# A change to a kernel

A Trainium2 kernel in raw Bass. Each change is traced through the code before it is run; then its result is given, and at the end why.

## The inputs

From the reference program:

~~~python
D_MODEL = 1024
BATCH = 1
SEQ = 512
DEPTH = 2
GRID_W = 64
CHUNK = 128
EPS = 1e-6
MIX_WIDTH = D_MODEL
RET_HEADS = 8
RET_DH = (MIX_WIDTH // 2) // RET_HEADS
RET_WIDTH = RET_HEADS * RET_DH
ROPE_BASE = 10000.0
NA_HEADS = 8
NA_DH = (MIX_WIDTH // 2) // NA_HEADS
NA_WIDTH = NA_HEADS * NA_DH
NA_WIN_R = 8
NA_WIN_C = 16
NA_QBLK = 16
AB_IN_DIM = 4 * RET_WIDTH + 3 * NA_WIDTH
SSD_INNER = 2 * D_MODEL
SSD_HEADDIM = 64
SSD_HEADS = SSD_INNER // SSD_HEADDIM
SSD_GROUPS = 4
SSD_HPG = SSD_HEADS // SSD_GROUPS
SSD_STATE = 128
SSD_CONV = 5
SSD_XBC = SSD_INNER + 2 * SSD_GROUPS * SSD_STATE
SSD_IN_DIM = SSD_INNER + SSD_XBC + 2 * SSD_HEADS
FFN_DIM = 2816
FFN_CONV = 3
N_EVEN = (DEPTH + 1) // 2
N_ODD = DEPTH // 2
CHUNK_2 = 64
N_MIXERS = 4
N_A = len(range(0, DEPTH, N_MIXERS))
N_B = len(range(1, DEPTH, N_MIXERS))
N_C = len(range(2, DEPTH, N_MIXERS))
N_D = len(range(3, DEPTH, N_MIXERS))
Q_BLOCK = 128
MLA_HEADS = 16
MLA_NOPE = 64
MLA_ROPE = 32
MLA_V = 64
def setup_inputs(seed=0):
    out = dict(first_inputs(seed))
    for name, value in second_inputs(seed + 1).items():
        if name != "x":
            out[name + "_2"] = value
    return out
def setup_inputs(seed=0):
    import zlib
    import numpy as np
    out = dict(_drawn_inputs(seed))
    spreads = {}
    factors = {'c_conv_b': 2.952,
     'norm_mix_2': 6.07,
     'norm_ffn_2': 3.682,
     'mla_q_norm_2': 8.0,
     'mla_kv_norm_2': 8.0,
     'mla_q_gain_2': 8.0,
     'mla_k_gain_2': 8.0,
     'mlstm_head_norm_2': 8.0}
    for name, (base, spread) in spreads.items():
        noise = np.random.default_rng([zlib.crc32(name.encode()), seed]).standard_normal(out[name].shape)
        drawn = base * np.exp(spread * noise) if base else spread * noise
        out[name] = __import__('jax').numpy.asarray(drawn.astype(out[name].dtype))
    for name, factor in factors.items():
        out[name] = (out[name] * factor).astype(out[name].dtype)
    return out
~~~

## The kernel

This version passes the check below. Parts that the changes do not touch are left out, as marked.

~~~python
import math
from contextlib import ExitStack
import numpy as np
import concourse.bass as bass
from concourse import mybir
F32 = mybir.dt.float32
F32R = mybir.dt.float32r
ALU = mybir.AluOpType
ACT = mybir.ActivationFunctionType
AX = mybir.AxisListType
P = 128
SEQ = 512
DM = 1024
KT = DM // P
NT = SEQ // P
EPS = 1e-6
HD = 64
# ... lines 18 to 55 left out
TABLES = {"base": [("ident", P), ("ones", P)],
# ... lines 57 to 61 left out
def shape_tables():
# ... lines 63 to 73 left out
    def angles(half, base_row, rows):
        inv = (f(1.0) / (f(10000.0) ** (np.arange(half, dtype=f) / f(half)))).astype(f)
        ang = np.arange(SEQ, dtype=f)[:, None] * inv[None, :]
        cos, sin = np.cos(ang).T.astype(f), np.sin(ang).T.astype(f)
# ... lines 78 to 81 left out
    cos, sin = angles(32, 0, P)
# ... lines 83 to 99 left out
class At:
    def __init__(self, base, r=None, step=4):
        self.base, self.r, self.step = base, r, step
    def __add__(self, k):
        return At(self.base + k, self.r, self.step)
    def half(self):
        return At(self.base // 2, self.r, self.step // 2)
    def quarter(self):
        return At(self.base // 4, self.r, self.step // 4)
    def value(self, mult=1, plus=0):
        b = self.base * mult + plus
        return b if self.r is None else self.r * (self.step * mult) + b
def tiles(eng, lo, hi, group=4):
# ... lines 113 to 120 left out
def build(nc, A, stop=None):
    with ExitStack() as ctx:
        sems = {}
        def sem(name):
            if name not in sems:
                sems[name] = ctx.enter_context(nc.semaphore(name))
            return sems[name]
# ... lines 128 to 144 left out
        mT, m_at = place("mT", KT * SEQ)
        rstd, _ = place("rstd", SEQ)
        sq, _ = place("sq", 2 * SEQ)
# ... lines 148 to 156 left out
        bank = [ctx.enter_context(nc.psum_tensor(f"bank{i}", [P, SEQ], F32)) for i in range(8)]
        def tile(m, lo=0, hi=P):
            if isinstance(m, At):
                if m.r is None:
                    m = m.base
                else:
                    return arena[lo:hi, bass.ds(m.value(SEQ), SEQ)]
            return arena[lo:hi, m * SEQ:(m + 1) * SEQ]
# ... lines 165 to 183 left out
        AB_T = table_map("ab", 28 * SEQ)
# ... lines 185 to 189 left out
        def const(v, lo=0, hi=P):
# ... lines 191 to 199 left out
        act_order, dve_order = ordered("act_order"), ordered("dve_order")
# ... lines 201 to 268 left out
        def act_rsqrt(act, src, dst, scale, eps, done, lo=0, hi=P):
# ... lines 270 to 288 left out
        def act_square(act, m):
            act.activation(mt(m), xt(m), ACT.Square).then_inc(sem("norm_sq"), 1)
# ... lines 291 to 407 left out
        def act_high(act, name, k):
            src, ready, _ = MIXERS[name]
            ready(act, k)
            if k.base >= 2:
                act.wait_ge(sem("w_used"), k.value(1, FIRST[name] - 1))
            c = (k.base % 2) * SEQ
            act.activation(ahi[:, c:c + SEQ], src(k), ACT.Copy).then_inc(sem("a_hi"), 1)
        def dve_low_part(dve, name, k):
            dve.wait_ge(sem("a_hi"), k.value(1, A0[name] + 1))
            c = (k.base % 2) * SEQ
            dve.tensor_tensor(alo[:, c:c + SEQ], MIXERS[name][0](k), ahi[:, c:c + SEQ], ALU.subtract).then_inc(sem("a_lo"), 1)
        def split_at(name, K, k):
            return k.r is not None or {"c_out": 2, "ml_out": 1}.get(name, 0) <= k.base < K - 1
        def act_down(act, name, K, begun):
            b0 = FIRST[name]
            for lo, hi in ((0, 4), (4, K - 2), (K - 2, K)):
                for k in tiles(act, lo, hi):
                    if lo or k.base >= begun:
                        act_high(act, name, k)
                    if split_at(name, K, k):
                        act_split(act, k + (b0 + 2))
        def dve_down(dve, name, K, begun):
            b0 = FIRST[name]
            for lo, hi in ((0, 4), (4, K - 2), (K - 2, K)):
                for k in tiles(dve, lo, hi):
                    if lo or k.base >= begun:
                        dve_low_part(dve, name, k)
# ... lines 435 to 440 left out
        def pe_down(pe, name, K, d, free):
            b0 = FIRST[name]
            order = BANKS_FREED.get(name, (4, 5, 6, 7, 0, 1, 2, 3))
            def part(k, m):
                return pe_product(pe, name, k, m)
            if name in FIRST_ROWS:
                pe_down_first(pe, name)
            last = K - 1 if d < 4 else K - 2
            for lo, hi in ((2, last),) if name in FIRST_ROWS else ((0, 1), (1, last)):
                for k in tiles(pe, lo, hi):
                    pe.wait_ge(sem("a_lo"), k.value(1, A0[name] + 1))
                    pe.wait_ge(sem("w_lo"), k.value(1, b0 + 1))
                    for m in order if lo == 0 else range(KT):
                        if lo == 0:
                            free(pe, m)
                        mm = part(k, m)
                    mm.then_inc(sem("w_used"), 1)
            skew = K - 1 - last
            for s in range(KT + 2 * skew):
# ... lines 460 to 463 left out
                if skew and s < KT:
                    mm = part(At(K - 2), s)
                    if s == KT - 1:
                        mm.then_inc(sem("w_used"), 1)
                if s >= 2 * skew:
                    m = s - 2 * skew
                    part(At(K - 1), m).then_inc(sem("down_done" if m < KT - 1 else "w_used"), 1)
            if d < 4:
                pe_post(pe, d)
        def pe_down_first(pe, name):
            for k, lo, hi in FIRST_ROWS[name]:
# ... lines 475 to 478 left out
                pe_row(pe, name, k, lo, hi)
        def pe_row(pe, name, k, lo, hi):
            if lo == 0:
                pe.wait_ge(sem("a_lo"), A0[name] + k + 1)
                pe.wait_ge(sem("w_lo"), FIRST[name] + k + 1)
            for m in BANKS_FREED[name][lo:hi]:
                if k == 0:
                    MIXERS[name][2](pe, m)
                mm = pe_product(pe, name, At(k), m)
            if hi == KT:
                mm.then_inc(sem("w_used"), 1)
# ... lines 490 to 500 left out
        def act_post(act, name, K, d):
            act_split(act, At(FIRST[name] + K + 1))
            for m in range(KT):
                wait_down(act, name, K, d, m)
                act.activation(post_sq(m), bank[m][:, :], ACT.Square).then_inc(sem("post_sq"), 1)
# ... lines 506 to 519 left out
        def dve_post(dve, name, K, d, g, g0):
# ... lines 521 to 524 left out
            for m in range(1, KT - 1):
                dve.wait_ge(sem("post_sq"), 8 * d + m + 1)
                ins = dve.tensor_tensor(post_sq(0), post_sq(0), post_sq(m), ALU.add)
                if m < KT - 2:
                    dve_order(dve, ins)
# ... lines 530 to 534 left out
            for m in range(KT + 2):
                if m == 0:
                    dve.tensor_tensor(mt(0), mt(0), rstd[:, :], ALU.mult).then_inc(sem("post_unit"), 1)
                    dve.wait_ge(sem("post_unit"), 8 * d + 1)
                    dve.tensor_tensor(xt(0), xt(0), mt(0), ALU.add).then_inc(sem("x_ready"), 1)
# ... lines 540 to 547 left out
        def pool_post(pool, d):
            for m in range(1, KT):
                pool.wait_ge(sem("post_unit"), 8 * d + m + 1)
                pool.tensor_tensor(xt(m), xt(m), mt(m), ALU.add).then_inc(sem("x_ready"), 1)
        def dve_add(dve, name, K, d):
            for m in range(KT + 1):
                if m < KT:
                    wait_down(dve, name, K, d, m)
                    dve.tensor_tensor(xt(m), xt(m), bank[m][:, :], ALU.add).then_inc(sem("x_ready"), 1)
# ... lines 557 to 560 left out
        D_OF = {"ab_out": (0, 8), "down0": (1, 22), "c_out": (2, 16), "down1": (3, 22),
                "mla_o": (4, 8), "mlp_down0": (5, 32), "ml_out": (6, 8), "mlp_down1": (7, 32)}
# ... lines 563 to 567 left out
        def cbuf(m):
            c = (m.base % 4) * SEQ
            return mT[:, c:c + SEQ]
        def ubuf(m):
            c = (4 + m.base % 4) * SEQ
            return mT[:, c:c + SEQ]
        def act_ffn_up(act, f):
            b0 = FIRST[f"up{f}"]
            for lo, hi in ((0, 4), (4, 40), (40, 44)):
                for m in tiles(act, lo, hi):
# ... lines 578 to 581 left out
                    if lo == 40 and m.base >= 42:
                        act_high(act, f"down{f}", At(m.base - 42))
# ... lines 584 to 591 left out
        def dve_ffn_up(dve, f):
            b0 = FIRST[f"up{f}"]
            for lo, hi in ((0, 4), (4, 40), (40, 44)):
                for m in tiles(dve, lo, hi):
# ... lines 596 to 599 left out
                    if lo == 40 and m.base >= 42:
                        dve_low_part(dve, f"down{f}", At(m.base - 42))
# ... lines 602 to 606 left out
                    dve.scalar_tensor_tensor(out=c[:, 1:SEQ], in0=u[:, 0:SEQ - 1], scalar=col("fw", m + 132 * f),
                                             in1=c[:, 1:SEQ], op0=ALU.mult, op1=ALU.add).then_inc(sem("ffn_left"), 1)
                    dve.wait_ge(sem("ffn_left"), m.value(1, 44 * f + 1))
                    dve.scalar_tensor_tensor(out=c[:, 0:SEQ - 1], in0=u[:, 1:SEQ], scalar=col("fw", m + (132 * f + 88)),
                                             in1=c[:, 0:SEQ - 1], op0=ALU.mult, op1=ALU.add).then_inc(sem("ffn_conv"), 1)
# ... lines 612 to 618 left out
        def act_mlp_up(act, f):
            b0 = FIRST[f"mlp_up{f}"]
            for lo, hi in ((0, 4), (4, MLP_TILES - 4), (MLP_TILES - 4, MLP_TILES)):
                for m in tiles(act, lo, hi):
# ... lines 623 to 626 left out
                    if lo == MLP_TILES - 4 and m.base >= MLP_TILES - 2:
                        act_high(act, f"mlp_down{f}", At(m.base - MLP_TILES + 2))
                    act.wait_ge(sem("mlp_relu"), m.value(1, 32 * f + 1))
                    act.activation(tile(m), tile(m), ACT.Square).then_inc(sem("mlp_hidden"), 1)
        def dve_mlp_up(dve, f):
            b0 = FIRST[f"mlp_up{f}"]
            for lo, hi in ((0, 4), (4, MLP_TILES - 4), (MLP_TILES - 4, MLP_TILES)):
                for m in tiles(dve, lo, hi):
# ... lines 635 to 638 left out
                    if lo == MLP_TILES - 4 and m.base >= MLP_TILES - 2:
                        dve_low_part(dve, f"mlp_down{f}", At(m.base - MLP_TILES + 2))
# ... lines 641 to 647 left out
        def dve_softplus(dve, k, y, t, stages=(0, 1, 2, 3)):
# ... lines 649 to 652 left out
            if 1 in stages:
                dve.wait_ge(sem("sp_exp"), k + 1)
                dve.tensor_scalar(w, u, 1.0, None, ALU.add).then_inc(sem("sp_w"), 1)
                dve.wait_ge(sem("sp_w"), 2 * k + 1)
                dve_order(dve, dve.tensor_scalar(c, w, 1.0, None, ALU.subtract))
                dve.tensor_tensor(c, u, c, ALU.subtract).then_inc(sem("sp_w"), 1)
            if 2 in stages:
                dve.wait_ge(sem("sp_w"), 2 * k + 2)
                dve.wait_ge(sem("sp_ln"), 2 * k + 2)
                dve_order(dve, dve.tensor_tensor(c, c, r, ALU.mult))
            if 3 in stages:
                dve_order(dve, dve.tensor_tensor(l, l, c, ALU.add))
                dve.scalar_tensor_tensor(out=y, in0=y, scalar=0.0, in1=l, op0=ALU.max, op1=ALU.add)\
# ... lines 666 to 677 left out
        def pe_scores(pe, n0, items, n, before):
            before(pe, n)
            if n:
                pe.wait_ge(sem("item_max"), n0 + n)
            it = items[n]
            for e in range(2):
                pe.matmul(bank[e][:, 0:it["w"]], it["q"][e], it["k"][e], start=True, stop=True)\
                    .then_inc(sem("item_scored"), 1)
# ... lines 686 to 688 left out
        def pe_softmax(pe, n0, items, soft, turned, turn_banks, first, before, hook, begun, part=None):
            N = len(items)
            lo, hi = part or (0, N + 3)
            def turn(n):
                w = items[n]["w"]
                first(pe, n)
                if n >= 2:
                    pe.wait_ge(sem("item_turned"), n0 + n - 1)
                for e in range(2):
                    pe.wait_ge(sem("item_normed"), 2 * (n0 + n) + e + 1)
                    out, at = turn_at(turn_banks, n, e, w)
                    for c in range(0, w, P):
                        mm = pe.transpose(out[:, at + c:at + c + P], soft(n, e)[:, c:c + P], ident)
                mm.then_inc(sem("item_transposed"), 1)
            def values(n):
                it = items[n]
                w = it["w"]
                pe.wait_ge(sem("item_turned"), n0 + n + 1)
                it["free"](pe)
                for c in range(w // P):
                    for e in range(2):
                        a = e * w + c * P
                        mm = pe.matmul(it["out"][e], it["v"][e][c], turned(n)[:, a:a + P], start=c == 0, stop=c == w // P - 1)
                mm.then_inc(sem("item_valued"), 1)
            for n in range(lo, hi):
                if begun <= n < N:
                    pe_scores(pe, n0, items, n, before)
                if n >= 3:
                    values(n - 3)
                if 0 <= n - 2 < N:
                    turn(n - 2)
                hook(pe, n)
        def act_softmax(act, n0, items, soft, turned, turn_banks, collect, hook, part=None):
            N = len(items)
            lo, hi = part or (0, N + 3)
            for n in range(lo, hi):
                if n >= 3:
                    collect(act, n - 3)
                if 0 <= n - 2 < N:
                    m = n - 2
                    w = items[m]["w"]
                    act.wait_ge(sem("item_transposed"), n0 + m + 1)
                    if m >= 2:
                        act.wait_ge(sem("item_valued"), n0 + m - 1)
                    if 2 * w <= SEQ:
                        ins = act.activation(turned(m)[:, 0:2 * w], bank[turn_banks(m)[0]][:, 0:2 * w], ACT.Copy)
                    else:
                        for e in range(2):
                            ins = act.activation(turned(m)[:, e * w:e * w + w], bank[turn_banks(m)[e]][:, 0:w], ACT.Copy)
                    ins.then_inc(sem("item_turned"), 1)
                if n < N:
                    w = items[n]["w"]
                    act.wait_ge(sem("item_max"), n0 + n + 1)
                    for e in range(2):
                        act.activation(soft(n, e)[:, 0:w], soft(n, e)[:, 0:w], ACT.Exp, bias=stat(0, n, e),
                                       scale=items[n]["scale"][e], accum_out=stat(1, n, e)).then_inc(sem("item_exp"), 1)
                hook(act, n)
        def dve_softmax(dve, n0, items, soft, ready, hook, part=None):
            N = len(items)
            lo, hi = part or (0, N + 1)
            for n in range(lo, hi):
                if n < N:
                    it = items[n]
                    w = it["w"]
                    ready(dve, n)
                    if n >= 3:
                        dve.wait_ge(sem("item_transposed"), n0 + n - 2)
                    for e in range(2):
                        dve.wait_ge(sem("item_scored"), 2 * (n0 + n) + e + 1)
                        dve_order(dve, dve.tensor_tensor_reduce(out=soft(n, e)[:, 0:w], in0=bank[e][:, 0:w], in1=it["bias"][e],
                                                                scale=1.0, scalar=NEG, op0=ALU.add, op1=ALU.max,
                                                                accum_out=stat(2, n, e)))
                    if it["minus"] is None:
                        dve.tensor_scalar(stat(0, n, 0, 2), stat(2, n, 0, 2), -1.0, None, ALU.mult).then_inc(sem("item_max"), 1)
                    else:
                        dve.tensor_tensor(stat(0, n, 0, 2), stat(2, n, 0, 2), it["minus"], ALU.mult).then_inc(sem("item_max"), 1)
                if n >= 1:
                    m = n - 1
                    w = items[m]["w"]
                    dve.wait_ge(sem("item_exp"), 2 * (n0 + m) + 2)
                    dve_order(dve, dve.reciprocal(stat(3, m, 0, 2), stat(1, m, 0, 2)))
                    for e in range(2):
                        dve.tensor_scalar(soft(m, e)[:, 0:w], soft(m, e)[:, 0:w], stat(3, m, e), None, ALU.mult)\
                            .then_inc(sem("item_normed"), 1)
                hook(dve, n)
# ... lines 774 to 776 left out
        RV, RG, NQ, NK, NV = 8, 12, 16, 20, 24
# ... lines 778 to 781 left out
        ab = {n: arena[:, a:a + w] for (n, w), a in zip(TABLES["ab"], [AB_T[n] for n, _ in TABLES["ab"]])}
        AB_FREE = NA_BIAS + NA_HEADS * RPB_READ
        def ret_table(h):
            w = WIDE - 1
            if h // 2 % 2 == 0:
                return mT[:, 2304 + h % 2 * w:2304 + (h % 2 + 1) * w]
            return over_hn[:, 3072 + 7 * SEQ:3072 + 7 * SEQ + w] if h % 2 == 0 else arena[:, AB_FREE:AB_FREE + w]
        def ret_arg(h):
            return mT[:, 2048 + h % 2 * P:2048 + (h % 2 + 1) * P]
        def ret_probs(s, e):
            a = (s % 2 * 2 + e) * SEQ
            return mT[:, a:a + SEQ]
# ... lines 794 to 800 stand in the diff
        def na_turn_banks(n):
            return (2 + n % 2,)
        def na_table(h, v):
            a = (h // 2 % 2 * 2 + h % 2) * 768 + v * 256
            return over_hn[:, a:a + 256]
        def act_ab_up(act):
            for lo, hi in ((0, 4), (4, 12), (12, 16), (16, 20), (20, 28)):
                for m in tiles(act, lo, hi):
# ... lines 809 to 814 left out
                    if lo == 12:
                        act.wait_ge(sem("ab_read"), m.value(1, 1))
# ... lines 817 to 825 left out
        def dve_ab_up(dve):
            for lo, hi in ((0, 4), (4, 16), (16, 20), (20, 28)):
                for m in tiles(dve, lo, hi) if lo < 20 else map(At, range(lo, hi)):
# ... lines 829 to 832 left out
                    if lo < 16:
                        dve_scaled(dve, "ab_in", m, 0, tile(m), "ab_read")
                    else:
                        dve_scaled(dve, "ab_in", m, 0, tile(m).rearrange("p (c r) -> p r c", r=ROWS), "ab_read",
                                   HD ** -0.5 if lo == 16 else None, "p (r c) -> p r c")
                    if lo == 0 and m.base == 3:
# ... lines 839 to 851 stand in the diff
            for j in range(4):
                mm = pe.transpose(bank[6 + i % 2][:, j * P:(j + 1) * P],
                                  tile((RV if i < 4 else NV) + j)[:, at:at + P], ident)
            mm.then_inc(sem("v_banked"), 1)
        def act_turn_values(act, lo, hi):
            for i in range(lo, hi):
# ... lines 858 to 869 stand in the diff
                dve.wait_ge(sem("ab_read"), 8)
            t = mT[:, (2 + n % 2) * SEQ:(3 + n % 2) * SEQ]
            dve.wait_ge(sem("rot_turned"), n + 1)
# ... lines 873 to 892 stand in the diff
                pe.wait_ge(sem("ret_probs"), 2 * s + 2)
                if s == 0:
                    pe.wait_ge(sem("v_turned"), 4)
                if t == 0 and j >= 2:
                    pe.wait_ge(sem("ret_out"), j - 1)
                for e in range(2):
                    lo, hi = rows(e)
                    c = t * SEQ + (2 * j + e) * HD
                    mm = pe.matmul(bank[2 + j % 2][lo:hi, :], vs_ret[:, c:c + HD], ret_probs(s, e), start=t == 0, stop=t == 3)
                mm.then_inc(sem("ret_valued"), 1)
# ... lines 903 to 914 stand in the diff
            dve_order(dve, dve.tensor_scalar(lg, lg, -1.0, None, ALU.mult))
            dve_softplus(dve, 0, lg, [over_a[:, i * 16:(i + 1) * 16] for i in range(5)])
            dve.tensor_scalar(stats[:, 20:28], lg[:, 0:8], -1.0, None, ALU.mult).then_inc(sem("ret_arg"), 1)
        def dve_ret_arg(dve, h):
# ... lines 919 to 922 left out
            mid = ab["dist"][:, 384:512]
            dve_order(dve, dve.tensor_scalar(ret_arg(h), mid, col("lgam", 8 + h), -1.0, ALU.mult, ALU.mult))
            dve.scalar_tensor_tensor(out=ret_arg(h), in0=mid, scalar=col("lgam", h), in1=ret_arg(h),
                                     op0=ALU.mult, op1=ALU.max).then_inc(sem("ret_arg"), 1)
        def act_ret_table(act, h):
            t, dist = ret_table(h), ab["dist"]
            if h == 2:
                act.wait_ge(sem("w_used"), FIRST["ab_in"] + 28)
            if h >= 4:
                act.wait_ge(sem("ret_probs"), 8 * (h // 2 - 1))
# ... lines 933 to 936 left out
        def dve_retention(dve):
            for s in range(16):
                j, t = divmod(s, 4)
                for e in range(2):
                    h = 2 * j + e
                    dve.wait_ge(sem("ret_table"), h + 1)
# ... lines 943 to 953 stand in the diff
                    act_ret_table(act, 2 * j + 2)
# ... lines 955 to 964 stand in the diff
                    pe.wait_ge(sem("ret_out"), j + 1)
                    pe.wait_ge(sem("ret_probs"), 32)
                    pe.matmul(bank[4][:, :], ab["blk64"], tile(RV + j), start=True, stop=True).then_inc(sem("gn_mean"), 1)
                if s == 3:
                    pe.wait_ge(sem("gn_sq"), j + 1)
                    pe.matmul(bank[5][:, :], ab["blk64"], sq[:, 0:SEQ], start=True, stop=True).then_inc(sem("gn_var"), 1)
        def gn_dve(dve, n):
            for j, s in gn_steps(n):
                y = tile(RV + j)
                if s == 1:
                    dve.wait_ge(sem("gn_mean"), j + 1)
                    dve.tensor_tensor(y, y, bank[4][:, :], ALU.subtract).then_inc(sem("gn_centered"), 1)
                if s == 5:
                    dve.wait_ge(sem("gn_rstd"), j + 1)
                    dve.wait_ge(sem("ret_gate"), j + 1)
                    dve_order(dve, dve.tensor_tensor(y, y, rstd[:, :], ALU.mult))
                    dve.scalar_tensor_tensor(out=y, in0=y, scalar=col("gn_g", j), in1=tile(RG + j), op0=ALU.mult,
# ... lines 982 to 992 stand in the diff
                        act.wait_ge(sem("gn_done"), j)
                    act_rsqrt(act, bank[5][:, :], rstd[:, :], 1.0, EPS, "gn_rstd")
        def na_free(n):
            j, b = divmod(n, 4)
# ... lines 997 to 1002 stand in the diff
        def na_item(n):
            j, b = divmod(n, 4)
            chunks = [SHIFT.index(KEY0[b]), SHIFT.index(KEY0[b] + P)]
            return {"w": 256, "q": [tile(NQ + j, *rows(e))[:, b * P:(b + 1) * P] for e in range(2)],
                    "k": [tile(NK + j, *rows(e))[:, KEY0[b]:KEY0[b] + 256] for e in range(2)],
                    "bias": [na_table(2 * j + e, (0, 1, 1, 2)[b]) for e in range(2)], "scale": [1.0] * 2, "minus": None,
                    "v": [[vs_na[:, i * SEQ + (2 * j + e) * HD:i * SEQ + (2 * j + e + 1) * HD] for i in chunks] for e in range(2)],
                    "out": [bank[6 + j % 2][rows(e)[0]:rows(e)[1], b * P:(b + 1) * P] for e in range(2)], "free": na_free(n)}
# ... lines 1011 to 1017 stand in the diff
        def na_collect(act, n):
            if n % 4 == 3:
                j = n // 4
                act.wait_ge(sem("item_valued"), n + 1)
                act.activation(tile(NV + j).rearrange("p (r c) -> p c r", r=ROWS),
                               bank[6 + j % 2][:, :].rearrange("p (c r) -> p c r", r=ROWS), ACT.Copy)\
                    .then_inc(sem("na_out"), 1)
        def pool_na_tables(pool):
# ... lines 1026 to 1033 stand in the diff
                    pool.tensor_tensor(wide(na_table(h, v), [8, SPAN], [1, ROWS]),
# ... lines 1035 to 1069 stand in the diff
            else:
                eng.wait_ge(sem("na_out"), k.base - 3)
        def ab_src(k):
# ... lines 1073 to 1079 stand in the diff
                pe.wait_ge(sem("item_turned"), 16)
            if m >= 6:
                pe.wait_ge(sem("na_out"), m - 3)
        XC, BM, CM = 16, 32, 36
        SSD_FREE = SSD_T["stepF"]
# ... lines 1085 to 1100 left out
        def ssd_raised(h, n=1):
            if h < 2:
                return arena[:, (14 + h) * SEQ:(14 + h + n) * SEQ]
            return mT[:, (h % 4) * SEQ:(h % 4 + n) * SEQ]
        def ssd_back(h):
            if h < 2:
                return tile(10 + h)
            return mT[:, (4 + h % 2) * SEQ:(5 + h % 2) * SEQ]
# ... lines 1109 to 1119 left out
        def ssd_squares(j):
            return sq[:, SEQ:2 * SEQ] if j % 4 == 1 else sq[:, 0:SEQ]
# ... lines 1122 to 1125 left out
        def pe_c_up(pe):
            def between(pe, m):
                pe_dt(pe, {6: 0, 8: 1, 12: 2}.get(m))
# ... lines 1129 to 1164 left out
        def dve_c_up(dve):
            def taps(m, between=None):
                c, u = cbuf(m), ubuf(m)
                dve.wait_ge(sem("c_center"), m.value())
                for i, (tap, s) in enumerate(((1, -1), (0, -2), (3, 1), (4, 2))):
# ... lines 1170 to 1172 left out
                    dve.scalar_tensor_tensor(out=o, in0=a, scalar=col("cw", m + (24 * tap - 1)), in1=o, op0=ALU.mult,
                                             op1=ALU.add).then_inc(sem("c_conv" if i == 3 else "c_tap"), 1)
# ... lines 1175 to 1204 left out
        def dve_dt(dve, m):
            if m == 0:
                dve.wait_ge(sem("c_read"), 1)
                dve_order(dve, dve.tensor_scalar(ssd_dt, ssd_dt, col("dtb", 0, 0, 64), None, ALU.add))
# ... lines 1209 to 1261 left out
        def pool_decays(pool):
            pool.wait_ge(sem("cs_row"), 2)
            pool.dma_start(A["cs"], ssd_cs).then_inc(sem("rows_stored"), 16)
            def raised(h):
# ... lines 1266 to 1270 left out
                for d, out in enumerate((ssd_raised(h), ssd_back(h))):
                    ins = pool.tensor_tensor(out.rearrange("p (t j) -> p t j", t=NT),
                                             ssd_row(h, d).rearrange("p (t j) -> p t j", t=NT),
                                             wide(ssd_bias(h, 0, d), [64, NT], [0, P]), ALU.add)
# ... lines 1275 to 1283 left out
            def added(j):
# ... lines 1285 to 1287 left out
                if j % 4:
                    pool.tensor_tensor(ssd_squares(1), ssd_squares(1), ssd_squares(0), ALU.add).then_inc(sem("ssd_added"), 1)
# ... lines 1290 to 1323 left out
        def pe_ssd(pe):
            def value(q):
# ... lines 1326 to 1331 left out
                for e in range(2):
                    c = ((2 * j + e) % 8) * HD
                    mm = pe.matmul(bank[6 + j % 2][e * HD:e * HD + HD, :], ssd_x(t)[:, c:c + HD],
# ... lines 1335 to 1375 left out
        def act_ssd(act):
            def square(j):
# ... lines 1378 to 1382 left out
                act.activation(ssd_squares(j), tile(XC + j), ACT.Square).then_inc(sem("ssd_sq"), 1)
# ... lines 1384 to 1418 left out
            act_high(act, "c_out", At(0))
            act_high(act, "c_out", At(1))
# ... lines 1421 to 1430 left out
        def dve_ssd(dve):
            def skip(j):
                y = tile(XC + j)
                dve.wait_ge(sem("ssd_valued"), 4 * (j + 1))
                dve.scalar_tensor_tensor(out=y, in0=y, scalar=col("dskip", j), in1=bank[6 + j % 2][:, :], op0=ALU.mult,
                                         op1=ALU.add).then_inc(sem("ssd_y"), 1)
# ... lines 1437 to 1484 left out
        def krope(lo=0, hi=P):
# ... lines 1486 to 1528 left out
        def act_latent_squares(act, i):
            a, b, _, _ = RMS[i]
            for m in range(a, b):
# ... lines 1532 to 1534 left out
                act.activation(latent_sq(m), tile(32 + m), ACT.Square).then_inc(sem("mla_sq"), 1)
# ... lines 1536 to 1563 left out
        def dve_rope_key(dve, stage):
# ... lines 1565 to 1569 left out
            else:
# ... lines 1571 to 1574 left out
                dve.tensor_tensor(krope(), krope(), mla_sin(), ALU.add).then_inc(sem("krope"), 1)
# ... lines 1576 to 1685 left out
        def act_mla_proj(act):
            def square_pair(s, src):
                if s >= 3:
                    act.wait_ge(sem("head_sum"), s - 2)
                act.activation(pair_squares(s), src[:, :], ACT.Square).then_inc(sem("pair_read"), 1)
            def read(i):
# ... lines 1692 to 1694 left out
                if kind == "rope":
                    act.activation(q_rope(j), src[:, :], ACT.Copy, scale=col("qgr")).then_inc(sem("rope_read"), 1)
                    for x, mask in enumerate(("even32", "odd32")):
                        if j >= 2:
                            act.wait_ge(sem("pair_sq"), 2 * (j - 2) + x + 1)
                        act.activation(rope_squares(j, x), src[:, :], ACT.Square, scale=col(mask)).then_inc(sem("rope_read"), 1)
# ... lines 1701 to 1740 left out
        def pool_mla(pool):
            for s in range(16):
# ... lines 1743 to 1748 left out
                pool.tensor_tensor(pair_squares(s), pair_squares(s), other, ALU.add).then_inc(sem("pair_sq"), 1)
# ... lines 1750 to 1815 left out
        def mla_collect(act, n):
            if n % 4 == 3:
                j = n // 4
                act.wait_ge(sem("item_valued"), len(NA_ITEMS) + n + 1)
                act.activation(over_hn[:, j * SEQ:(j + 1) * SEQ], bank[4 + j % 2][:, :], ACT.Copy).then_inc(sem("mla_out"), 1)
        def nothing(eng, n=None):
            pass
        def pe_mla_soft(pe, part):
# ... lines 1824 to 1838 left out
            def hook(pe, n):
                for k, lo, hi in {32: ((0, 0, 2),), 33: ((0, 2, 3), (1, 0, 1)), 34: ((1, 1, 3),)}.get(n, ()):
                    pe_row(pe, "mla_o", k, lo, hi)
            pe_softmax(pe, len(NA_ITEMS), MLA_ITEMS, mla_soft, mla_turned, mla_turn_banks, first, before, hook, 0, part)
        def act_mla_soft(act, part):
            def hook(act, n):
                if 8 <= n < 12:
                    act_split_quarter(act, FIRST["mla_o"] + 1, n - 8)
                if n in (30, 31):
                    act_high(act, "mla_o", At(n - 30))
            act_softmax(act, len(NA_ITEMS), MLA_ITEMS, mla_soft, mla_turned, mla_turn_banks, mla_collect, hook, part)
        def dve_mla_soft(dve, part):
            def hook(dve, n):
                if 12 <= n < 16:
                    dve_split_quarter(dve, FIRST["mla_o"] + 1, n - 12)
                if n in (30, 31):
                    dve_low_part(dve, "mla_o", At(n - 30))
            def ready(dve, n):
                if n == 0:
                    dve.wait_ge(sem("q_scaled"), 2)
            dve_softmax(dve, len(NA_ITEMS), MLA_ITEMS, mla_soft, ready, hook, part)
# ... lines 1860 to 1872 left out
        def mla_banks(pe, m):
            n0 = len(NA_ITEMS)
# ... lines 1875 to 1885 left out
        vs_ml = mT
# ... lines 1887 to 1902 left out
        def ml_gate_start(n):
            return {0: 0, 3: 1, 6: 2, 8: 3, 10: 4, 12: 5, 14: 6}.get(n)
        def ml_gate_end(n):
            return {2: 0, 4: 1, 7: 2, 9: 3, 11: 4, 13: 5, 15: 6}.get(n)
# ... lines 1907 to 1925 left out
        def pe_ml_up(pe):
            def between(pe, m):
                pe_ml_gates(pe, {5: 0, 6: 1, 8: 2}.get(m))
# ... lines 1929 to 1943 left out
        def dve_ml_gates(dve, m):
            if m == 1:
                dve.wait_ge(sem("ml_c"), 1)
                dve_order(dve, dve.tensor_scalar(ml_g, ml_g, GATE_CAP, None, ALU.mult))
                dve_order(dve, dve.tensor_scalar(ml_f, ml_g, -1.0, None, ALU.mult))
            if m <= 4:
                dve_softplus(dve, 2, ml_f, ml_tmp, (m - 1,))
        def dve_ml_weights(dve):
# ... lines 1952 to 1954 left out
            dve.tensor_tensor(w_s.rearrange("p (t g) -> p t g", t=NT), cv, gv, ALU.add).then_inc(sem("ml_w"), 1)
# ... lines 1956 to 1995 left out
        def pool_ml(pool):
# ... lines 1997 to 2002 left out
            for h in range(ML_HEADS):
                pool.wait_ge(sem("ml_sq"), 2 * h + 2)
                pool.tensor_tensor(sq[:, 0:SEQ], sq[:, 0:SEQ], sq[:, SEQ:2 * SEQ], ALU.add).then_inc(sem("ml_added"), 1)
        def ml_bank(h, i):
            return bank[2 + 3 * (h % 2) + i]
        def pe_ml_total(pe, h):
            pe.wait_ge(sem("ml_added"), h + 1)
            pe.matmul(ml_bank(h, 2)[:, :], ones, sq[:, 0:SEQ], start=True, stop=True).then_inc(sem("ml_sum"), 1)
# ... lines 2011 to 2054 left out
        def act_ml(act):
# ... lines 2056 to 2064 left out
            def squares(h):
                for i in range(2):
                    act.wait_ge(sem("ml_h"), 2 * h + i + 1)
                    if h:
                        act.wait_ge(sem("ml_sum"), h)
                    act.activation(sq[:, i * SEQ:(i + 1) * SEQ], tile(8 + 2 * h + i), ACT.Square).then_inc(sem("ml_sq"), 1)
# ... lines 2071 to 2082 left out
            for n in range(16):
# ... lines 2084 to 2097 left out
                if n >= 6 and t == 2:
                    squares(h - 1)
# ... lines 2100 to 2103 left out
            act_high(act, "ml_out", At(0))
            act_high(act, "ml_out", At(1))
# ... lines 2106 to 2108 left out
            squares(3)
# ... lines 2110 to 2112 left out
        def dve_ml_gate(dve, h):
            dve.wait_ge(sem("ml_rstd"), h + 1)
            for i in range(2):
                y = tile(8 + 2 * h + i)
                dve_order(dve, dve.scalar_tensor_tensor(out=y, in0=y, scalar=col("hnorm", 2 * h + i), in1=ml_r(h),
# ... lines 2118 to 2120 left out
        def dve_ml(dve):
# ... lines 2122 to 2128 left out
            def clamp(n):
# ... lines 2130 to 2132 left out
                dve.tensor_scalar(ml_clamped(n), bc_ml[:, h * SEQ + t * P:h * SEQ + (t + 1) * P],
                                  w_s[:, t * 4 + h:t * 4 + h + 1], CAP, ALU.add, ALU.min).then_inc(sem("ml_clamped"), 1)
# ... lines 2135 to 2142 left out
            for n in range(16):
# ... lines 2144 to 2165 left out
                if n == 14:
                    dve_ml_gate(dve, 1)
                    dve_low_part(dve, "ml_out", At(0))
# ... lines 2169 to 2171 left out
            dve_low_part(dve, "ml_out", At(1))
# ... lines 2173 to 2190 left out
        def hidden(kind, base):
            def ready(eng, k):
                eng.wait_ge(sem(kind), k.value(1, base + 1))
            return ready
        def hidden_banks(kind, total):
            def free(pe, m):
                if m < 4:
                    pe.wait_ge(sem(kind), total - 3 + m)
# ... lines 2199 to 2211 stand in the diff
            return 2
        def act_out(act, name):
            d, K = D_OF[name]
            act_down(act, name, K, begun(name))
            if d < 4:
# ... lines 2217 to 2247 left out
        def _(pool):
# ... lines 2249 to 2251 left out
            pool.dma_start(arena[:, AB_T["blk64"]:AB_T["blk64"] + TABLE_WORDS["ab"]], A["t_ab"])\
# ... lines 2253 to 2272 left out
        def _(act):
# ... lines 2274 to 2278 left out
            act_ab(act)
            act_out(act, "ab_out")
# ... lines 2281 to 2291 left out
            act_out(act, "mla_o")
# ... lines 2293 to 2300 left out
        def _(dve):
# ... lines 2302 to 2305 left out
            dve_ab(dve)
            dve_out(dve, "ab_out")
# ... lines 2308 to 2316 left out
            dve_out(dve, "mla_o")
# ... lines 2318 to 2326 left out
        def _(pe):
            pe_ab_up(pe)
            pe_ab(pe)
            pe_out(pe, "ab_out")
# ... lines 2331 to 2339 left out
            pe_out(pe, "mla_o")
# ... lines 2341 to 2347 left out
def lay_out(inp):
# ... lines 2349 to 2371 left out
    ukv = a("mla_w_ukv_2")[0].reshape(KV_RANK, MLA_HEADS // 2, 2, 2, HD).transpose(0, 1, 3, 2, 4)
# ... lines 2373 to 2398 left out
    parts = {"mix_pre": by_feature(a("norm_mix_pre")), "mix_post": by_feature(a("norm_mix_post")),
# ... lines 2400 to 2403 left out
             "dskip": by_feature(np.repeat(a("c_d_skip")[0], HD)), "cnorm": by_feature(a("c_norm_g")),
# ... lines 2405 to 2432 left out
~~~

## The check

Each version is built for the chip and then run in the instruction-level simulator with its race detector on. The run must end, and the outputs must be finite and agree with the reference within bounds. A version can fail by a data race, a semaphore race, a deadlock, NaN or inf, wrong values, a read of memory that it has not written, or a refusal by the build. The simulator fills memory that was never written with NaN and refuses most reads of bytes that still belong to an earlier tile.

## Change 1, to the kernel above

~~~diff
--- before.py
+++ after.py
@@ -794,7 +794,7 @@
         def ret_minus(h):
             return stats[:, 20 + h:21 + h]
         def na_soft(n, e):
-            a = (0, 512, 2560)[n % 3] + e * 256
+            a = (2560, 0, 512)[n % 3] + e * 256
             return mT[:, a:a + 256]
         def na_turned(n):
             return mT[:, 3072 + n % 2 * SEQ:3072 + (n % 2 + 1) * SEQ]
@@ -839,13 +839,15 @@
                         dve_ret_decays(dve)
                     if lo == 16 and m.base in (17, 18):
                         dve_ret_arg(dve, m.base - 17)
-                    if lo == 20:
+                    if lo == 20 and m.base < 27:
                         dve_rotary(dve, m.base - 20)
         def pe_turn_value(pe, i):
             if i == 0:
                 pe.wait_ge(sem("ab_read"), 12)
             if i == 4:
                 pe.wait_ge(sem("ab_read"), 28)
+            if i == 5:
+                pe.wait_ge(sem("ret_probs"), 4)
             if i >= 2:
                 pe.wait_ge(sem("v_turned"), i - 1)
             at = i * P if i < 4 else SHIFT[i - 4]
@@ -858,12 +860,13 @@
                 act.wait_ge(sem("v_banked"), i + 1)
                 dst = vs_ret[:, i * SEQ:(i + 1) * SEQ] if i < 4 else vs_na[:, (i - 4) * SEQ:(i - 3) * SEQ]
                 act.activation(dst, bank[6 + i % 2][:, :], ACT.Copy).then_inc(sem("v_turned"), 1)
+        ROTARY = (0, 4, 1, 5, 2, 6, 3, 7)
         def pe_rotary(pe, n):
             if n == 0:
                 pe.wait_ge(sem("tables_loaded"), 16)
             else:
                 pe.wait_ge(sem("rot_done"), n)
-            pe.matmul(bank[4 + n % 2][:, :], ab["rot"], tile(n), start=True, stop=True).then_inc(sem("rot_turned"), 1)
+            pe.matmul(bank[4 + n % 2][:, :], ab["rot"], tile(ROTARY[n]), start=True, stop=True).then_inc(sem("rot_turned"), 1)
         def dve_rotary(dve, n):
             if n == 0:
                 dve.wait_ge(sem("tables_loaded"), 16)
@@ -873,20 +876,32 @@
             if n >= 2:
                 dve.wait_ge(sem("rot_done"), n - 1)
             dve.tensor_tensor(t, bank[4 + n % 2][:, :], ab["sin"], ALU.mult).then_inc(sem("rot_sin"), 1)
-            dve_order(dve, dve.tensor_tensor(tile(n), tile(n), ab["cos"], ALU.mult))
+            x = tile(ROTARY[n])
+            dve_order(dve, dve.tensor_tensor(x, x, ab["cos"], ALU.mult))
             dve.wait_ge(sem("rot_sin"), n + 1)
-            dve.tensor_tensor(tile(n), tile(n), t, ALU.add).then_inc(sem("rot_done"), 1)
+            dve.tensor_tensor(x, x, t, ALU.add).then_inc(sem("rot_done"), 1)
         def rows(h):
             return (h % 2) * HD, (h % 2) * HD + HD
+        def ret_bank(s, e):
+            if s == 1:
+                return bank[3 + 4 * e]
+            return bank[(6 if s == 14 else 4 * (s % 2)) + e]
         def pe_retention(pe):
             def scores(s):
                 j, t = divmod(s, 4)
-                pe.wait_ge(sem("rot_done"), 8 if s else 5)
+                pe.wait_ge(sem("rot_done"), 8 if s == 3 else 2 * j + 2)
+                if s == 0:
+                    pe.wait_ge(sem("ab_read"), 26)
+                if s == 1:
+                    pe.wait_ge(sem("ab_read"), 28)
+                    pe.wait_ge(sem("v_turned"), 4)
+                if s == 14:
+                    pe.wait_ge(sem("v_turned"), 11)
                 if s >= 2:
                     pe.wait_ge(sem("ret_probs"), 2 * s - 2)
                 for e in range(2):
                     lo, hi = rows(e)
-                    pe.matmul(bank[4 * (s % 2) + e][:, :], tile(4 + j, lo, hi)[:, t * P:(t + 1) * P], tile(j, lo, hi),
+                    pe.matmul(ret_bank(s, e)[:, :], tile(4 + j, lo, hi)[:, t * P:(t + 1) * P], tile(j, lo, hi),
                               start=True, stop=True).then_inc(sem("ret_scored"), 1)
             def value(s):
                 j, t = divmod(s, 4)
@@ -903,12 +918,14 @@
             for s in range(17):
                 if s < 16:
                     scores(s)
-                else:
-                    pe_scores(pe, 0, NA_ITEMS, 0, na_before)
+                if s == 1:
+                    pe_rotary(pe, 7)
                 if 1 <= s <= 7:
                     pe_turn_value(pe, s + 3)
                 if s >= 1:
                     value(s - 1)
+                if s in (14, 15):
+                    pe_na(pe, (s - 14, s - 13))
         def dve_ret_decays(dve):
             lg = cols[:, COL["lgam"]:COL["lgam"] + 16]
             dve.wait_ge(sem("cols_loaded"), 16)
@@ -943,11 +960,15 @@
                     dve.wait_ge(sem("ret_scored"), 2 * s + e + 1)
                     if s >= 2:
                         dve.wait_ge(sem("ret_valued"), s - 1)
-                    dve.scalar_tensor_tensor(out=ret_probs(s, e), in0=bank[4 * (s % 2) + e][:, :], scalar=HD ** -0.5,
+                    dve.scalar_tensor_tensor(out=ret_probs(s, e), in0=ret_bank(s, e)[:, :], scalar=HD ** -0.5,
                                              in1=ret_table(h)[:, 384 - t * P:896 - t * P], op0=ALU.mult, op1=ALU.mult)\
                         .then_inc(sem("ret_probs"), 1)
                 if t < 2 and j < 3:
                     dve_ret_arg(dve, 2 * j + 2 + t)
+                if s == 1:
+                    dve_rotary(dve, 7)
+                if s >= 14:
+                    dve_na(dve, (s - 14, s - 13))
         def act_retention(act):
             for j in range(4):
                 if j < 3:
@@ -955,10 +976,12 @@
                     act_ret_table(act, 2 * j + 3)
                 if j == 0:
                     act_turn_values(act, 4, 11)
+                if j == 3:
+                    act_na(act, (0, 2))
                 act.wait_ge(sem("ret_valued"), 4 * (j + 1))
                 act.activation(tile(RV + j), bank[2 + j % 2][:, :], ACT.Copy).then_inc(sem("ret_out"), 1)
         def gn_steps(n):
-            return [(j, n - 3 * j) for j in range(4) if 0 <= n - 3 * j < 6]
+            return [(j, n - 3 * j - 2) for j in range(4) if 0 <= n - 3 * j - 2 < 6]
         def gn_pe(pe, n):
             for j, s in gn_steps(n):
                 if s == 0:
@@ -982,11 +1005,6 @@
                                              op1=ALU.mult).then_inc(sem("gn_done"), 1)
         def gn_act(act, n):
             for j, s in gn_steps(n):
-                if s == 2:
-                    act.wait_ge(sem("gn_centered"), j + 1)
-                    if j:
-                        act.wait_ge(sem("gn_var"), j)
-                    act.activation(sq[:, 0:SEQ], tile(RV + j), ACT.Square).then_inc(sem("gn_sq"), 1)
                 if s == 4:
                     act.wait_ge(sem("gn_var"), j + 1)
                     if j:
@@ -997,6 +1015,7 @@
             def free(pe):
                 if n == 0:
                     pe.wait_ge(sem("v_turned"), 11)
+                    pe.wait_ge(sem("ret_probs"), 30)
                 if b == 0 and j >= 2:
                     pe.wait_ge(sem("na_out"), j - 1)
             return free
@@ -1011,7 +1030,7 @@
         NA_ITEMS = [na_item(n) for n in range(16)]
         def na_before(pe, n):
             if n == 0:
-                pe.wait_ge(sem("ret_probs"), 30)
+                pe.wait_ge(sem("ret_probs"), 26)
         def na_first(pe, n):
             if n < 2:
                 pe.wait_ge(sem("ret_out"), 3 + n)
@@ -1026,8 +1045,16 @@
             pool.wait_ge(sem("tables_loaded"), 16)
             pool.wait_ge(sem("bias_loaded"), 16)
             pool.wait_ge(sem("w_used"), FIRST["ab_in"] + 28)
+            def squares(j):
+                pool.wait_ge(sem("gn_centered"), j + 1)
+                if j:
+                    pool.wait_ge(sem("gn_var"), j)
+                y = tile(RV + j)
+                pool.tensor_tensor(sq[:, 0:SEQ], y, y, ALU.mult).then_inc(sem("gn_sq"), 1)
             for h in range(8):
                 if h >= 4:
+                    if h % 2 == 0:
+                        squares(h // 2 - 2)
                     pool.wait_ge(sem("item_max"), 4 * (h // 2 - 1))
                 for v, shift in enumerate((16, 8, 0)):
                     a = NA_BIAS + h * RPB_READ + shift * 15
@@ -1035,35 +1062,50 @@
                                        wide(arena[:, a:a + 1], [15, SPAN], [1, ROWS]),
                                        wide(ab["namask"][:, v * 256:v * 256 + 1], [8, SPAN], [1, ROWS]), ALU.add)\
                         .then_inc(sem("na_table"), 1)
+            squares(2)
+            squares(3)
         def pe_ab_up(pe):
             def between(pe, m):
                 if 16 <= m < 20:
                     pe_turn_value(pe, m - 16)
-                if m >= 20:
+                if 20 <= m < 27:
                     pe_rotary(pe, m - 20)
             pe_up(pe, "ab_in", 0, [(2, 4, None, 0), (4, 16, "ab_read", -3)] + [(m, m + 1, "ab_read", -3) for m in range(16, 28)],
                   between)
-        def pe_ab(pe):
-            pe_retention(pe)
-            pe_softmax(pe, 0, NA_ITEMS, na_soft, na_turned, na_turn_banks, na_first, na_before, gn_pe, 1)
-        def act_ab(act):
-            act_retention(act)
+        def pe_na(pe, part):
+            def hook(pe, n):
+                gn_pe(pe, n)
+                for k, lo, hi in {15: ((0, 0, 1),), 16: ((1, 0, 1), (0, 1, 2)), 17: ((1, 1, 2), (0, 2, 3), (1, 2, 3)),
+                                  18: ((0, 3, 4), (1, 3, 4))}.get(n, ()):
+                    pe_row(pe, "ab_out", k, lo, hi)
+            pe_softmax(pe, 0, NA_ITEMS, na_soft, na_turned, na_turn_banks, na_first, na_before, hook, 0, part)
+        def act_na(act, part):
             def hook(act, n):
                 gn_act(act, n)
-                if n in (14, 15):
-                    act_high(act, "ab_out", At(n - 14))
-            act_softmax(act, 0, NA_ITEMS, na_soft, na_turned, na_turn_banks, na_collect, hook)
-        def dve_ab(dve):
-            dve_retention(dve)
+                if n in (8, 11, 14, 18):
+                    na_collect(act, {8: 3, 11: 7, 14: 11, 18: 15}[n])
+                if n in (10, 13):
+                    act_high(act, "ab_out", At(n // 3 - 3))
+            act_softmax(act, 0, NA_ITEMS, na_soft, na_turned, na_turn_banks, nothing, hook, part)
+        def dve_na(dve, part):
             def ready(dve, n):
                 dve.wait_ge(sem("na_table"), 6 * (n // 4) + 6)
-                if n == 0:
+                if n == 1:
                     dve.wait_ge(sem("ret_valued"), 15)
             def hook(dve, n):
                 gn_dve(dve, n)
-                if n in (14, 15):
-                    dve_low_part(dve, "ab_out", At(n - 14))
-            dve_softmax(dve, 0, NA_ITEMS, na_soft, ready, hook)
+                if n in (11, 14):
+                    dve_low_part(dve, "ab_out", At(n // 3 - 3))
+            dve_softmax(dve, 0, NA_ITEMS, na_soft, ready, hook, part)
+        def pe_ab(pe):
+            pe_retention(pe)
+            pe_na(pe, (2, 19))
+        def act_ab(act):
+            act_retention(act)
+            act_na(act, (2, 19))
+        def dve_ab(dve):
+            dve_retention(dve)
+            dve_na(dve, (2, 17))
         def ab_ready(eng, k):
             if k.base < 4:
                 eng.wait_ge(sem("gn_done"), k.base + 1)
@@ -1073,7 +1115,9 @@
             return tile(RV + k.base) if k.base < 4 else tile(NV + k.base - 4)
         def ab_free(pe, m):
             if m == 4:
-                pe.wait_ge(sem("gn_done"), 4)
+                pe.wait_ge(sem("gn_centered"), 4)
+            if m == 5:
+                pe.wait_ge(sem("gn_rstd"), 4)
             if m == 0:
                 pe.wait_ge(sem("item_max"), 16)
             if m == 2:
@@ -2199,13 +2243,14 @@
             return free
         MIXERS = {"ab_out": (ab_src, ab_ready, ab_free), "c_out": (ssd_src, ssd_ready, ssd_free),
                   "mla_o": (mla_src, mla_ready, mla_banks), "ml_out": (ml_src, ml_ready, ml_banks)}
-        BANKS_FREED = {"ab_out": (4, 5, 0, 1, 2, 3, 6, 7), "mla_o": (0, 1, 4, 2, 3, 6, 7, 5),
+        BANKS_FREED = {"ab_out": (4, 0, 1, 5, 2, 3, 6, 7), "mla_o": (0, 1, 4, 2, 3, 6, 7, 5),
                        "c_out": (5, 3, 2, 1, 0, 6, 7, 4), "ml_out": (1, 2, 3, 4, 5, 6, 0, 7)}
         for f in range(2):
             MIXERS[f"down{f}"] = (tile, hidden("ffn_hidden", 22 * f), hidden_banks("ffn_u", 44 * (f + 1)))
             MIXERS[f"mlp_down{f}"] = (tile, hidden("mlp_hidden", 32 * f), hidden_banks("mlp_relu", 32 * (f + 1)))
         POST = {0: ("mix_post", 0), 1: ("ffn_post", 0), 2: ("mix_post", 8), 3: ("ffn_post", 8)}
-        FIRST_ROWS = {"mla_o": ((0, 3, 5), (1, 3, 5), (0, 5, 8), (1, 5, 8)),
+        FIRST_ROWS = {"ab_out": ((0, 4, 6), (1, 4, 6), (0, 6, 8), (1, 6, 8)),
+                      "mla_o": ((0, 3, 5), (1, 3, 5), (0, 5, 8), (1, 5, 8)),
                       "c_out": ((0, 0, 7), (1, 0, 2), (1, 2, 6), (0, 7, 8), (1, 6, 7), (1, 7, 8)),
                       "ml_out": ((0, 0, 4), (1, 0, 4), (0, 4, 8), (1, 4, 8))}
         def begun(name):
~~~

### Trace

1. Hunks in diff order.
 - `na_soft`: slot order becomes mT 2560, 0, 512.
 - `dve_ab_up`: `dve_rotary` runs in the projection only for n = 0..6. `pe_turn_value(5)` gains a wait on `ret_probs` 4.
 - `ROTARY`: tiles turn in the order 0,4,1,5,2,6,3,7.
 - `ret_bank`: banks 3,7 at s=1, banks 6,7 at s=14, otherwise 0,1 or 4,5. The `scores` waits change.
 - `pe_retention`: adds `pe_rotary(7)` at s=1, and `pe_na` at s=14,15.
 - `dve_retention`: adds `dve_rotary(7)` at s=1, and `dve_na` at s=14,15.
 - `act_retention`: adds `act_na(0,2)` at j=3. `gn_steps` shifts by 2.
 - `gn_act` loses its Square; Pool `squares` takes over `gn_sq`.
 - `na_free` and `na_before` exchange `ret_probs` thresholds 30 and 26.
 - `pe_ab_up`: `pe_rotary` for n = 0..6.
 - `pe_na`, `act_na`, `dve_na` split the softmax, add `pe_row` and `na_collect` hooks and move the `act_high` and `dve_low_part` hooks.
 - `ab_free`, `BANKS_FREED` and `FIRST_ROWS` change for `ab_out`.

2. `na_soft` slots. Slot n=0 is mT 2560..3071. That lies in the tables of heads 4 and 5 (mT from 2304), which DVE last reads at s=11; DVE writes slot 0 at s=14. The scores behind that write wait for `ret_probs` 26, so DVE has completed 24 as well. Slot n=1 is mT 0..511, where `ret_probs(14,0)` lies. `ready` waits for `ret_valued` 15, which value(14) raises. Slot n=2 follows the same wait. These places close.

3. Rotary order. s=0 needs tiles 0 and 4, and `rot_done` 2 gives exactly those. s=3 waits for 8, and PE issues later scores after it, so tiles up to 7 are turned for j=1..3.

4. Score banks. s=0 uses 0,1 after `ab_read` 26. The body of `pe_up` is left out, but the -3 offset fits four rotating banks, in which projections 24 and 25 hold 0 and 1. s=1 uses 3 and 7 after `ab_read` 28 and `v_turned` 4. The next writer of bank 7 is `pe_turn_value(5)`, held by the added `ret_probs` 4. s=14 takes 6,7 after `v_turned` 11. Scores of item 0 take banks 0,1, last read for s=12, whose probabilities bring `ret_probs` to 26. Bank 5 receives `pe_rotary(7)`, and the first score there is s=3, held by `rot_done` 8. The PSUM banks are in order here.

5. Does the moved `dve_rotary(7)` have a free scratch buffer? The code has `t = mT[:, (2 + n % 2) * SEQ:(3 + n % 2) * SEQ]`. With n=7 this is mT 1536..2047. Previously all eight rotary steps preceded retention on the DVE queue. Now n=7 runs after the probabilities of s=1.
 `ret_probs(s, e)` has `a = (s % 2 * 2 + e) * SEQ`. For s=1, e=1 this is (2+1)*512 = 1536, so mT 1536..2047. The bytes are identical.

6. Which order is enforced between the t write and the reader of that probability tile?
 DVE at s=1: two `scalar_tensor_tensor` writes raise `ret_probs` to 3 and 4, then `dve_ret_arg(3)`, then `dve_rotary(7)`. The latter waits on `rot_turned` 8 and `rot_done` 6, then executes `dve.tensor_tensor(t, bank[5], sin)` over mT 1536..2047.
 PE at s=1: scores(1), `pe_rotary(7)` (which raises `rot_turned` to 8 once `rot_done` is 7), `pe_turn_value(4)`, value(0). PE at s=2: scores(2), `pe_turn_value(5)`, value(1). value(1) waits for `ret_probs` 4 and reads `ret_probs(1, 1)` as its moving operand.
 The matmul that releases DVE comes before value(1) in PE order, so `rot_turned` 8 says nothing about value(1). DVE waits on no `ret_valued` count before the t write: its first such wait is at s=2, for 1.

7. Could the reverse order be enforced, and would it help? scores(2) waits for `rot_done` 2 and `ret_probs` 2. `pe_turn_value(5)` waits for `ret_probs` 4 and `v_turned` 4. None of these requires `rot_sin` 8 or `rot_done` 8; the first such wait is in scores(3), after value(1). So the write and the read are unordered in both directions. If the write lands first, value(1) multiplies rotary products instead of head-1 probabilities, finite but wrong. The Trainium skill's architecture overview describes the engines as independent processors ordered only through semaphores, and unsynchronised access to one memory as a hazard; nothing else stands between the two engines.

8. Is the tile rewritten in time? The next write of mT 1536 is s=3, e=1, far after value(1) may run. In the projection, n=1,3,5 wrote the same t before any probability existed, so only n=7 collides. Scratch at 1024 (even n) is last used by n=6, and DVE finishes that before s=1. The fault is local to this one step.

9. Remaining places. `gn_pe` for j=0 first waits at n=2 for `ret_out` 1 and `ret_probs` 32, both raised within retention. Pool `squares(0)` waits for `gn_centered` 1 (DVE hook n=3) ahead of the tables of heads 4 and 5, which DVE needs only at n=8. `squares(1)` needs n=6 and `gn_var` 1 from PE n=5, before n=12. No cycle appears. SBUF operands suit Pool; it touches no PSUM.

10. Act at j=3 waits for `item_max` 2, which needs `ret_valued` 15. PE value(12..14) needs `ret_out` 2, raised earlier, so this moves. Bank 4 for `ab_out` waits for `gn_centered` 4 (DVE n=12) and bank 5 for `gn_rstd` 4 (Act n=15), ahead of PE hooks 15 and 17. `na_collect` of 15 at Act n=18 follows PE values(15) at n=18. The ranges end at 19, 19 and 17, covering N+3 and N+1.

11. Weighing. Banks, counts and part ranges hold in the printed lines. One fault remains, and it is present on every schedule as an absent order: DVE's scratch write at mT 1536..2047 for n=7 against PE's read of `ret_probs(1,1)` in value(1). A wrong value may also result, but the race detector should meet the conflicting pair first. The forecast is a data race early in retention.

Verdict before the run: it fails with a data race (chance of passing: 4 in 100).

### Result

The version failed with a data race.

~~~text
RaceCondition: Single-core race (core 0)
WRITE(mT_57) without proper synchronization with prior op READ(mT_57) which is PE instruction #715, but this WRITE is only synchronized with PE instructions through #701.
Prior Instruction I-8825 :  PE Matmult out=[dt.float32@bank2_set+32768:[[512, 64], [1, 512]]] in=[dt.float32@mT_57_set+1536:[[4096, 128], [1, 512]], dt.float32@over_a_66_set+576:[[2048, 128], [1, 64]]] start_tensor_calc=False stop_tensor_calc=False tile_size=(128, 64) tile_position=(0, 64)  update:S[ret_valued]++1
Current Instruction I-4333 : DVE TensorTensor wait:S[rot_done]>=6 out=[dt.float32@mT_57_set+1536:[[4096, 128], [1, 512]]] in=[dt.float32@bank5_set:[[512, 128], [1, 512]], dt.float32@arena_63_set+15104:[[24094, 128], [1, 512]]] op=AluOpType.mult  update:S[rot_sin]++1
~~~

## Trying a fix

Steps 5 to 7 found it: the message's WRITE at mT_57+1536, waiting only on `rot_done` 6, is `t` for n=7; PE #715 reads `ret_probs(1, 1)` in value(1). DVE needs `ret_valued` 2 before writing; a wait there keeps both the placement and the scratch.

~~~diff
--- before.py
+++ after.py
@@ -876,4 +876,6 @@
             if n >= 2:
                 dve.wait_ge(sem("rot_done"), n - 1)
+            if n == 7:
+                dve.wait_ge(sem("ret_valued"), 2)
             dve.tensor_tensor(t, bank[4 + n % 2][:, :], ab["sin"], ALU.mult).then_inc(sem("rot_sin"), 1)
             x = tile(ROTARY[n])
~~~

value(1) raises `ret_valued` to 2 after both its reads, so the scratch write follows them. No cycle is seen: on the way there PE waits for `ret_probs` 4, already raised, and `v_turned` 4; only scores(3) asks for `rot_done` 8. Later increments of `ret_valued` are ordered behind the counted ones. The remaining risk is a second fault, hidden so far, in the moved softmax, in `squares` or in a left-out line. Chance of passing: 83 in 100.

The patched version passed the check.

The pass confirms the missing wait in the simulator; the patched version was not run on a chip. It is a cure: the scratch write now follows value(1). DVE gives up the overlap of the sine product for n=7 with value(1). One wording is incomplete and one is false. "waiting only on `rot_done` 6" names the wait that the message prints on the WRITE, while `dve_rotary` waits for `rot_turned` 8 before it. And "only scores(3) asks for `rot_done` 8" omits s=12 to 15, where `2 * j + 2` is 8.

## Why change 1 failed

As far as the other engine's reads go, a buffer may be overwritten once the writer has waited for a count raised by that engine's last read or by a later compute instruction of it. A count raised by an earlier instruction of that engine does not cover the read.

Before the change, all eight rotary steps preceded retention on DVE and scores(1) waited for `rot_done` 8, so the scratch was finished with before any probability lay there. By the skill's architecture overview, engines are ordered only by semaphores, so a chip could multiply rotary products as probabilities (not run).

The trace in hindsight. The forecast was right, by the right cause: steps 5 and 6 found the exact pair, and steps 7 and 8 showed that it is unordered and confined to n=7.

Two side facts are false. Step 1: "exchange `ret_probs` thresholds 30 and 26"; `na_before` drops from 30 to 26, while `na_free` gains 30 and never had 26. Step 10: "ahead of PE hooks 15 and 17"; bank 5 has index 3 in `(4, 0, 1, 5, 2, 3, 6, 7)`, first used at hook 18.

Step 4 partly rested on the left-out body of `pe_up`. The patched version keeps every bank and part range of steps 2, 4, 9 and 10 and adds one wait, so those doubts are settled for the simulator with that wait in place.

To carry over. When one step of a loop is moved to a later phase, compute its scratch address for that index and look for a buffer of the new phase on the same bytes. Then check that a wait covers the other engine's last read of it, and not merely an earlier instruction of that engine.
